# A change to a kernel

A Trainium2 kernel in raw Bass. Each change is traced through the code before it is run; then its result is given, and at the end why.

## The inputs

From the reference program:

~~~python
D_MODEL = 2048
BATCH = 1
SEQ = 512
DEPTH = 1
SB_HEADS = 8
SB_HEAD_DIM = 128
SB_WIDTH = SB_HEADS * SB_HEAD_DIM
SB_BLOCK = 128
HG_HEADS = 8
HG_KEY_DIM = 128
HG_VAL_DIM = 128
HG_K_WIDTH = HG_HEADS * HG_KEY_DIM
HG_V_WIDTH = HG_HEADS * HG_VAL_DIM
HG_CHUNK = 64
IN_COLS = 3 * SB_WIDTH + 2 * HG_K_WIDTH + 2 * HG_V_WIDTH + 2 * D_MODEL
D_FF = 5632
CONV_WIDTH = 3
EPS = 1e-6
kernel_name = "hybrid_stickbreaking_hgrn2_convffn"
_drawn_inputs = setup_inputs
def setup_inputs(seed: int = 0) -> dict:
    key = jax.random.key(seed)
    ks = jax.random.split(key, 16)
    f32 = jnp.float32
    nrm = lambda k, shape, s: jax.random.normal(k, shape, f32) * s
    return {
        "x": nrm(ks[0], (BATCH, SEQ, D_MODEL), 1.0),
        "g_mix": 1.0 + nrm(ks[1], (DEPTH, D_MODEL), 0.02),
        "w_in": nrm(ks[2], (DEPTH, D_MODEL, IN_COLS), D_MODEL ** -0.5),
        "g_q": 1.0 + nrm(ks[3], (DEPTH, SB_HEAD_DIM), 0.02),
        "g_k": 1.0 + nrm(ks[4], (DEPTH, SB_HEAD_DIM), 0.02),
        "lb_logits": nrm(ks[5], (DEPTH + 1, HG_K_WIDTH), 0.5),
        "g_hg_out": 1.0 + nrm(ks[6], (DEPTH, HG_VAL_DIM), 0.02),
        "p_a": nrm(ks[7], (DEPTH, SB_WIDTH, D_MODEL), SB_WIDTH ** -0.5),
        "p_b": nrm(ks[8], (DEPTH, HG_V_WIDTH, D_MODEL), HG_V_WIDTH ** -0.5),
        "w_o": nrm(ks[9], (DEPTH, D_MODEL, D_MODEL), D_MODEL ** -0.5),
        "g_ffn": 1.0 + nrm(ks[10], (DEPTH, D_MODEL), 0.02),
        "w_up": nrm(ks[11], (DEPTH, D_MODEL, 2 * D_FF), D_MODEL ** -0.5),
        "conv_w": nrm(ks[12], (DEPTH, CONV_WIDTH, 2 * D_FF), CONV_WIDTH ** -0.5),
        "conv_b": nrm(ks[13], (DEPTH, 2 * D_FF), 0.02),
        "w_down": nrm(ks[14], (DEPTH, D_FF, D_MODEL), D_FF ** -0.5),
    }
def setup_inputs(seed=0):
    import zlib
    import numpy as np
    out = dict(_drawn_inputs(seed))
    spreads = {}
    factors = {'g_mix': 4.102,
     'g_q': 28.393,
     'g_k': 26.674,
     'lb_logits': 2.908,
     'g_hg_out': 8.0,
     'g_ffn': 13.263,
     'conv_b': 13.085}
    for name, (base, spread) in spreads.items():
        noise = np.random.default_rng([zlib.crc32(name.encode()), seed]).standard_normal(out[name].shape)
        drawn = base * np.exp(spread * noise) if base else spread * noise
        out[name] = __import__('jax').numpy.asarray(drawn.astype(out[name].dtype))
    for name, factor in factors.items():
        out[name] = (out[name] * factor).astype(out[name].dtype)
    return out
~~~

## The kernel

This version passes the check below. Parts that the changes do not touch are left out, as marked.

~~~python
import numpy as np
import concourse.bass as bass
from concourse import mybir
F32 = mybir.dt.float32
F32R = mybir.dt.float32r
I32 = mybir.dt.int32
ALU = mybir.AluOpType
ACT = mybir.ActivationFunctionType
P = 128
SEQ = 512
DM = 2048
KT = DM // P
# ... lines 13 to 42 left out
KP = KT // 2
# ... lines 44 to 46 left out
WC = 7 * P
GROUPS_F = [[0, 1]] + [list(range(4 * g + 2, 4 * g + 6)) for g in range(10)] + [[FT - 2, FT - 1]]
STAGES, END_STAGES, END = 2, 8, 168
LAST = 2
# ... lines 51 to 57 left out
        slots += [("up", f, kp) for kp in range(KP)]
        if 2 <= f < 6:
            slots += [("down", [whole(c, 0), whole(c + 1, 0)]) for c in range(4 * (f - 2), 4 * (f - 1), 2)]
        elif f >= 6:
            slots += [("down", [whole(c, (f - 2) // 4)]) for c in range((f - 2) % 4 * 4, (f - 2) % 4 * 4 + 4)]
    def pair(c):
        nonlocal d
        d += 2
        return [("down", [(c, d - 2, GROUPS_F[10], True, False)]),
                ("down", [(c, d - 2, GROUPS_F[11], False, True), (c + 1, d - 1, GROUPS_F[11], True, False)]),
                ("down", [(c + 1, d - 1, GROUPS_F[10], False, True)])]
    slots += pair(8)
    slots += [("down", [whole(c, 11), whole(c + 1, 11)]) for c in range(0, 8, 2)]
    return slots + pair(10) + pair(12) + pair(14)
TABLE = feed_forward_slots()
SLOTS = len(TABLE)
# ... lines 74 to 79 stand in the diff
assert SLOTS == 528 and TABLE[LOOP0] == ("up", 6, 0) and TABLE[LOOP_END] == ("up", 38, 0)
DOWNS = sorted((d, c) for t in TABLE if t[0] == "down" for c, d, _, _, last in t[1] if last)
assert END == min(part[1] for t in TABLE[START_F[-1] + CYCLE:] for part in t[1])
assert [d for d, c in DOWNS] == list(range((len(GROUPS_F) - 1) * KT + 8))
S4, A12, A22, A11, S1, S3, S2 = range(7)
B21, B22, B11, T1, T3, T2, T4 = range(7)
PRODUCTS = [(A11, B11, 0, 0), (S2, T2, 0, 1), (A12, B21, 1, 0), (S4, B22, 1, 1),
            (A22, T4, 2, 0), (S1, T1, 2, 1), (S3, T3, 3, 0)]
DVE_STEPS4 = 7
TILES_G = HEADS * HEAD_TILES
TILES2 = TILES_G + GATES
TILES3 = TILES2 + 2 * KT
ROW = [0, 512, 896, 1152, 1280]
P_MIX, P_FFN, P_CONV = 0, KT, 2 * KT
P_LB0 = P_CONV + 2 * FT * 4
P_LB1 = P_LB0 + HEADS
P_GQ = P_LB1 + HEADS
P_GK, P_GH = P_GQ + 1, P_GQ + 2
# ... lines 98 to 105 stand in the diff
    def did(self, ins):
        ins.then_inc(self.sem, 1)
        self.n += 1
    def wait(self, back=0):
        self.eng.wait_ge(self.sem, self.base + (self.n - back))
def build_program(nc, x_t, wstream, wgates, wslots, wfirst, params, out_t):
    gates_dram = nc.dram_tensor("gates_scratch", (KT, 2, P, SEQ), F32, kind="Internal").ap()
    sums_dram = nc.dram_tensor("sums_scratch", (NGATE + NPRE, P, WC), F32, kind="Internal").ap()
    base = (nc.sbuf_base + 63) // 64 * 64
    T = SEQ * 4
    def sb(name, cols, at, dt=F32):
        return nc.alloc_sbuf_tensor_at(name, [P, cols], dt, offset=base + at)
    w_raw = [sb(f"w_raw{j}", UC, 8 * UC * j) for j in range(WSLOTS)]
    w_lo = [sb(f"w_lo{j}", UC, 8 * UC * j, F32R) for j in range(WSLOTS)]
    w_hi = [sb(f"w_hi{j}", UC, 8 * UC * j + 4 * UC, F32R) for j in range(WSLOTS)]
    R1 = 12 * WSLOTS * UC
# ... lines 122 to 219 left out
    sem = nc.alloc_semaphore
# ... lines 221 to 227 left out
    u_hi_ready, u_ready, x_sq_ready = sem("u_hi_ready"), sem("u_ready"), sem("x_sq_ready")
    sumsq_ready, rms_sum, rms_ms, rms_rs, rms_step = (
        sem(n) for n in ("sumsq_ready", "rms_sum", "rms_ms", "rms_rs", "rms_step"))
    lb_exp, lb_max = sem("lb_exp"), sem("lb_max")
    sq_hi_ready, sq_ready, ssq_done, ms_ready, rs_ready = (
        sem("sq_hi_ready"), sem("sq_ready"), sem("ssq_done"), sem("ms_ready"), sem("rs_ready"))
    qk_ready, vt_done, vt_ready = sem("qk_ready"), sem("vt_done"), sem("vt_ready")
    z_done, z_masked, log1p_ready, sp_ready = sem("z_done"), sem("z_masked"), sem("log1p_ready"), sem("sp_ready")
    sp_hi_ready, sp_lo_ready, c_done, prob_ready = (
        sem("sp_hi_ready"), sem("sp_lo_ready"), sem("c_done"), sem("prob_ready"))
    mix_done, sig_ready, silu_done = sem("mix_done"), sem("sig_ready"), sem("silu_done")
    xl_ready, lev_done, sel_ready, cross_ready = (
        sem("xl_ready"), sem("lev_done"), sem("sel_ready"), sem("cross_ready"))
    yb_ready = sem("yb_ready")
    prod_ready, prod_hi_ready, prod_lo_ready = sem("prod_ready"), sem("prod_hi_ready"), sem("prod_lo_ready")
    u_raw_ready, gt_step, gt_ready, t_hi_ready, t_kp_ready = (
        sem("u_raw_ready"), sem("gt_step"), sem("gt_ready"), sem("t_hi_ready"), sem("t_kp_ready"))
    gw_step, gw_sums, gp1_ready, gate_step = sem("gw_step"), sem("gw_sums"), sem("gp1_ready"), sem("gate_step")
    sums_step = [sem(f"sums_step{j}") for j in range(4)]
    gate_stored = [sem(f"gate_stored{j}") for j in range(2)]
    y_hi_ready, y_ready = sem("y_hi_ready"), sem("y_ready")
    gate_in = [sem(f"gate_in{j}") for j in range(2)]
    gate_sig, m_raw_ready, m_hi_ready, m_ready = (
        sem("gate_sig"), sem("m_raw_ready"), sem("m_hi_ready"), sem("m_ready"))
    xr_in = [sem(f"xr_in{j}") for j in range(2)]
    h_stored = [sem(f"h_stored{j}") for j in range(2)]
    h_sq_ready, v_raw_ready, t_step, t_ready, v_hi_ready, v_ready = (
        sem("h_sq_ready"), sem("v_raw_ready"), sem("t_step"), sem("t_ready"), sem("v_hi_ready"), sem("v_ready"))
    w4_in = [sem(f"w4_in{j}") for j in range(RING)]
    w4_step, w4_sums, w4_hi_ready, w4_ready, slot_done = (
        sem("w4_step"), sem("w4_sums"), sem("w4_hi_ready"), sem("w4_ready"), sem("slot_done"))
    p1_ready, up_out, first_out, a_ready, dve4_step = (
        sem("p1_ready"), sem("up_out"), sem("first_out"), sem("a_ready"), sem("dve4_step"))
    pad_ready, conv_start, conv_ready, silu_ready = (
        sem("pad_ready"), sem("conv_start"), sem("conv_ready"), sem("silu_ready"))
    s_raw_ready, s_hi_ready, s_ready = sem("s_raw_ready"), sem("s_hi_ready"), sem("s_ready")
    down_out = sem("down_out")
# ... lines 265 to 277 left out
        at_ = LOOP0 + c
# ... lines 279 to 283 left out
    def summed(n):
        return isinstance(n, int) and n < NPRE
# ... lines 286 to 318 left out
    with nc.Block() as block:
        @block.sync
        def _(sp_):
            def load_unit(n, slot):
                sp_.dma_start(w_raw[slot][:, :], wstream[n, :, :]
                              if isinstance(n, int) else wstream[bass.ds(n, 1), :, :]
                              .rearrange("o p c -> (o p) c")).then_inc(w_in_slot[slot], 16)
            def load_slot(n, ring):
                sp_.dma_start(w4_raw[ring][:, 0:SC], wslots[n, :, :]
                              if isinstance(n, int) else wslots[bass.ds(n, 1), :, :]
                              .rearrange("o p c -> (o p) c")).then_inc(w4_in[ring], 16)
            XC = KT * SEQ // 8
            sp_.dma_start(par[:, :], params).then_inc(par_in, 16)
            load_unit(0, 0)
            for e in range(8):
                sp_.dma_start(x_in[:, e * XC:(e + 1) * XC], x_t[:, e * XC:(e + 1) * XC]).then_inc(x_arrived[e], 16)
                if e == 2:
                    load_unit(1, 1)
            load_unit(2, 2)
            load_unit(3, 3)
            with sp_.Fori(1, START_P // WSLOTS) as r:
                for slot in range(WSLOTS):
                    sp_.wait_ge(unit_done, r * WSLOTS + (slot + 1))
                    load_unit(r * WSLOTS + slot, slot)
            sp_.wait_ge(sums_step[3], 16 * NGATE)
            for j in range(PAIR_SLOTS):
                n = START_P + j
                sp_.wait_ge(unit_done, n + 1)
                if j % 2 == 0:
                    sp_.dma_start(w_raw[n % WSLOTS][:, 0:WC], sums_dram[j // 2, :, :]).then_inc(w_in_slot[n % WSLOTS], 16)
                else:
                    sp_.dma_start(w_raw[n % WSLOTS][:, 0:SC], wgates[j // 2, :, :]).then_inc(w_in_slot[n % WSLOTS], 16)
            with sp_.Fori(START2 // WSLOTS, START4 // WSLOTS) as r:
                for slot in range(WSLOTS):
                    sp_.wait_ge(unit_done, r * WSLOTS + (slot + 1))
                    load_unit(r * WSLOTS + (slot - PAIR_SLOTS), slot)
            sp_.wait_ge(sums_step[3], 16 * (NGATE + NPRE))
            for n in range(NPRE):
                if n < RING:
                    sp_.wait_ge(unit_done, WSLOTS + START4 - WSLOTS + min(n, WSLOTS - 1) + 1)
                else:
                    sp_.wait_ge(slot_done, n - RING + 1)
                sp_.dma_start(w4_raw[n % RING][:, :], sums_dram[NGATE + n, :, :]).then_inc(w4_in[n % RING], 16)
            with sp_.Fori(NPRE // RING, SLOTS // RING) as r:
                for ring in range(RING):
                    sp_.wait_ge(slot_done, r * RING + (ring + 1 - RING))
                    load_slot(r * RING + ring, ring)
            _, c = DOWNS[-LAST]
            d = max(d for d, c_ in DOWNS[:-LAST] if c_ >= c)
            for e in range(d + 1 - STAGES, d + 1):
                _, done, value = stage_of(e)
                sp_.wait_ge(done, value)
            sp_.wait_ge(slot_done, SLOTS - RING)
            sp_.dma_start(part_sum[:, :], out_t[:, c * SEQ:]).then_inc(part_sum_in, 16)
            sp_.wait_ge(last_ready, 1)
            sp_.dma_start(out_t[:, c * SEQ:(c + 1) * SEQ], last_out[:, 0:SEQ]).then_inc(last_stored, 16)
            for half in range(2):
                at_ = SEQ + HALF * half
                sp_.wait_ge(last_ready, 2 + half)
                sp_.dma_start(out_t[:, c * SEQ + at_:c * SEQ + at_ + HALF],
                              last_out[:, at_:at_ + HALF]).then_inc(last_stored, 16)
            sp_.wait_ge(last_stored, 16 * 3)
        @block.gpsimd
        def _(pool):
# ... lines 383 to 390 left out
            step(pool.memset(nmask[:, :], MASKED))
            step(pool.affine_select(out=ident[:, :], in_=ones[:, :], compare_op=ALU.is_equal, fill=0.0,
                                    base=0, pattern=[[-1, P]], channel_multiplier=1))
            step(pool.affine_select(out=ntri[:, :], in_=nones[:, :], compare_op=ALU.is_ge, fill=0.0,
                                    base=0, pattern=[[-1, P]], channel_multiplier=1))
            step(pool.affine_select(out=nmask[:, :], in_=nmask[:, :], compare_op=ALU.is_ge, fill=0.0,
                                    base=0, pattern=[[-1, P]], channel_multiplier=1))
            for L in range(LEVELS):
                m, g = 1 << L, 64 >> L
                mv = lmask[:, L * 64:(L + 1) * 64].rearrange("p (j r) -> p j r", j=g)
                ov = ones[:, 0:64].rearrange("p (j r) -> p j r", j=g)
                step(pool.affine_select(out=mv, in_=ov, compare_op=ALU.is_ge, fill=0.0,
                                        base=0, pattern=[[-2 * m, g], [0, m]], channel_multiplier=1))
                step(pool.affine_select(out=mv, in_=mv, compare_op=ALU.is_ge, fill=0.0,
                                        base=m - 1, pattern=[[2 * m, g], [0, m]], channel_multiplier=-1))
            pool.sem_inc(const_ready, 1)
            def first_sums(stage_, batch):
# ... lines 408 to 413 stand in the diff
                        pool.dma_start(sums_dram[n, :, :], wfirst[n, :, :]).then_inc(sums_step[0], 16)
                    if stage_ == 1:
                        pool.dma_start(at_(S1, 2), at_(A22, 2), accum_op=ALU.add).then_inc(sums_step[1], 16)
                    if stage_ == 2:
                        pool.dma_start(at_(S2), at_(S1), accum_op=ALU.add).then_inc(sums_step[2], 16)
                    if stage_ == 3:
                        pool.dma_start(at_(S4), at_(S2), accum_op=ALU.add).then_inc(sums_step[3], 16)
            batches = (NGATE + NPRE) // BATCH
            for turn in range(batches + 3):
                if turn < HEADS:
                    pool.wait_ge(unit_done, WSLOTS + turn * HEAD_UNITS + 10)
                for stage_ in range(3, -1, -1):
                    if 0 <= turn - stage_ < batches:
                        first_sums(stage_, turn - stage_)
            def load_gates(c, j):
                src = gates_dram[c, :, :, :] if isinstance(c, int) else \
                    gates_dram[bass.ds(c, 1), :, :, :].rearrange("o a p c -> (o a) p c")
                pool.dma_start(g_in[j][:, :].rearrange("p (a c) -> p a c", a=2),
                               src.rearrange("a p c -> p a c")).then_inc(gate_in[j], 16)
            for g in range(GATES):
                if g == GATES - 2:
                    for j in range(2):
                        pool.wait_ge(gate_stored[j], 16 * 2)
                    pool.wait_ge(unit_done, gate_unit(GATE_PAIRS - 1) - 1)
                    for j in range(2):
# ... lines 439 to 463 left out
            for d, c in DOWNS[:-LAST]:
                buf, done, _ = stage_of(d)
                pool.wait_ge(down_out, GROUP + d + 1)
                pool.dma_start(out_t[:, c * SEQ:(c + 1) * SEQ], buf[:, :], accum_op=ALU.add).then_inc(done, 16)
                while seen < (d if d < END else d - END_STAGES + 2):
                    _, done, value = stage_of(seen)
                    pool.wait_ge(done, value)
                    pool.sem_inc(stage_free, 1)
                    seen += 1
            for d in range(seen, len(DOWNS) - LAST):
                _, done, value = stage_of(d)
                pool.wait_ge(done, value)
        @block.scalar
        def _(act):
# ... lines 478 to 517 left out
            def inv_sqrt_start(ready, value, done):
# ... lines 519 to 521 left out
                act.activation(rs[:, :], rs[:, :], ACT.Exp, scale=-0.5).then_inc(done, 1)
# ... lines 523 to 526 left out
            def head_steps(i, hh, p):
                def per(a, b):
                    return i * (HEADS_PER_BODY * a) + (hh * a + b)
# ... lines 530 to 571 left out
                        ins = act.activation(S[:, b * SEQ + b * P:(b + 1) * SEQ], Z[b][:, b * P:SEQ], ACT.Exp)
                    ins.then_inc(prob_ready, 1)
                    tile_ready(3)
                    act.activation(pre[:, :], pre[:, :], ACT.Sigmoid).then_inc(sig_ready, 1)
                    tile_ready(4)
                    act.activation(rs[:, :], qn[:, :], ACT.Sigmoid).then_inc(sig_ready, 1)
                if p == 10 + 3 * late:
                    act.wait_ge(mix_done, per(2, 1))
                    act.activation(cols(y_raw, per(1, 0)), misc_a[:, :], ACT.Copy).then_inc(act_step, 1)
                    steps.n += 1
                if p == 12 + late:
                    act.wait_ge(vt_done, per(2, 2))
                    act.activation(v_tok[:, :], misc_b[:, :], ACT.Copy).then_inc(vt_ready, 1)
                    act.wait_ge(prod_ready, per(2, 2))
                    act.activation(prod_hi[:, :], prod[:, :], ACT.Copy).then_inc(prod_hi_ready, 1)
                if p == 13 + late:
# ... lines 588 to 605 stand in the diff
                    for p in range(HEAD_UNITS):
                        split_ahead(0, i, BODY1, hh * HEAD_UNITS + p)
                        if not (isinstance(i, int) and hh == 0):
                            head_steps(i, hh - 1, HEAD_UNITS + p)
                        head_steps(i, hh, p)
            phase1_body(0)
            first = steps.n
            with act.Fori(1, HEADS // HEADS_PER_BODY) as i:
                steps.base, steps.n = (i - 1) * ACT_STEPS1, first
                phase1_body(i)
                assert steps.n == first + ACT_STEPS1, steps.n - first
            steps.base, steps.n = 0, first + (HEADS // HEADS_PER_BODY - 1) * ACT_STEPS1
            def gate_hi(j):
                n = START_P + j
                if j % 2 == 0:
                    act.wait_ge(w_in_slot[n % WSLOTS], 16 * (n // WSLOTS + 1))
# ... lines 622 to 630 left out
            def high_sums(kp):
                act.wait_ge(gt_ready, kp + 1)
                act.activation(t_hi[kp][:, :], t_raw[:, :], ACT.Copy).then_inc(t_hi_ready, 1)
# ... lines 634 to 640 left out
                act.activation(y_hi[:, c * YC:(c + 1) * YC], y_raw[:, c * YC:(c + 1) * YC],
                               ACT.Copy).then_inc(y_hi_ready, 1)
            for u in range(2 * GATE_TILES):
                if u + LEAD < 2 * GATE_TILES:
                    split_ahead(START_G, 0, 0, u)
                else:
                    gate_hi(u + LEAD - 2 * GATE_TILES)
                if u == 0:
                    load_tables(EXP_LN_SET)
                head_steps(HEADS // HEADS_PER_BODY, -1, HEAD_UNITS + u)
                if u in T_UNITS:
                    high_sums(T_UNITS.index(u))
            for j in range(PAIR_SLOTS):
                if j > 0 and j % KP == 0:
                    gate_p1(j // KP - 1)
                if j + LEAD < PAIR_SLOTS:
# ... lines 657 to 662 stand in the diff
            load_tables(SIGMOID_SET)
            with act.Fori(0, KT // 2) as i:
                for c in range(2):
                    for p in range(2):
                        split_ahead(START2, i, 2 * 2, 2 * c + p)
                        if p == 0:
                            act.wait_ge(gate_in[c], i * 16 + 16)
                            act.activation(g_in[c][:, :], g_in[c][:, :], ACT.Sigmoid).then_inc(gate_sig, 1)
                        if p == 1:
                            act.wait_ge(m_raw_ready, i * 2 + (c + 1))
                            act.activation(cols(m_hi, i * 2 + c), cols(m_raw, i * 2 + c),
                                           ACT.Copy).then_inc(m_hi_ready, 1)
            def tile3(c):
                i = c // 2
                act.wait_ge(tile_out, 2 + TILES3 + c + 1)
                if c % 2 == 0 and i >= 3:
# ... lines 679 to 745 left out
            def position(n):
# ... lines 747 to 798 left out
                if f == FT - 1:
# ... lines 800 to 808 left out
                    if q > CYCLE:
                        for c, d, _, _, last in TABLE[n - 1][1]:
# ... lines 811 to 820 left out
        def _(dve):
# ... lines 822 to 859 left out
            steps.did(dve.tensor_tensor(x_sq[:, 0:XC], x_sq[:, 0:XC], x_sq[:, XC:2 * XC], ALU.add))
            split_lo(3, 3)
            dve.wait_ge(x_sq_ready, 4)
            steps.did(dve.tensor_tensor(x_sq[:, 2 * XC:3 * XC], x_sq[:, 2 * XC:3 * XC],
                                        x_sq[:, 3 * XC:4 * XC], ALU.add))
            split_lo(4, 0)
            steps.wait()
            steps.did(dve.tensor_tensor(x_sq[:, 0:XC], x_sq[:, 0:XC], x_sq[:, 2 * XC:3 * XC], ALU.add))
            steps.wait()
            steps.did(dve.tensor_tensor(x_sq[:, 0:XC // 2], x_sq[:, 0:XC // 2], x_sq[:, XC // 2:XC], ALU.add))
            steps.wait()
            dve.tensor_tensor(sq[:, :], x_sq[:, 0:SEQ], x_sq[:, SEQ:2 * SEQ], ALU.add).then_inc(sumsq_ready, 1)
            dve.wait_ge(lb_exp, 1)
            steps.did(dve.tensor_tensor(lb[:, 2 * HEADS:3 * HEADS], lb[:, 0:HEADS], lb[:, HEADS:2 * HEADS], ALU.add))
# ... lines 874 to 878 left out
            steps.did(dve.tensor_scalar(lb[:, HEADS:2 * HEADS], lb[:, 0:HEADS], -1.0, 1.0, ALU.mult, ALU.add))
            STEPS0 = steps.n
            def mean_square(psum, width, done):
                dve.tensor_scalar(ms[:, :], psum[:, :], 1.0 / width, EPS, ALU.mult, ALU.add).then_inc(done, 1)
            def newton(st, out):
# ... lines 884 to 887 left out
                st.did(dve.tensor_scalar(tmp[:, :], tmp[:, :], -0.5, 1.5, ALU.mult, ALU.add))
# ... lines 889 to 918 left out
            def select(rnd):
                for L in ROUND[rnd]:
                    m, g = 1 << L, 64 >> L
                    zb, at_ = LEVEL_AT[L]
                    mask = lmask[:, L * 64:(L + 1) * 64].rearrange("p (j r) -> p j r", j=g) \
                        .bitcast(I32).unsqueeze(1).broadcast_to((P, NB, g, m))
                    data = Z[zb][:, at_:at_ + 256].rearrange("p (b j r) -> p b j r", b=NB, j=g)
                    ins = dve.copy_predicated(diagonal(m), mask, data)
                    if rnd == 0 or L != ROUND[rnd][-1]:
                        steps.did(ins)
                        steps.wait()
                        dve.memset(wait_cell[:, :], 0.0)
                if rnd == 0:
                    mask = ident[:, :].bitcast(I32).unsqueeze(1).broadcast_to((P, NB, P))
                    ins = dve.copy_predicated(diagonal(0), mask,
                                              Z[2][:, :].rearrange("p (b t) -> p b t", b=NB))
                ins.then_inc(sel_ready, 1)
            def head_steps(i, hh, p):
                def per(a, b):
                    return i * (HEADS_PER_BODY * a) + (hh * a + b)
# ... lines 939 to 971 left out
                if p in SUMSQ[late]:
                    k = SUMSQ[late][p]
# ... lines 974 to 984 left out
                if p == 6 + 3 * late:
                    dve.wait_ge(z_done, per(1, 1))
                    for b in range(NB):
                        ins = dve.tensor_tensor(Z[b][:, b * P:(b + 1) * P], Z[b][:, b * P:(b + 1) * P],
                                                mask[:, :], ALU.add)
                    ins.then_inc(z_masked, 1)
                if p == 7 + 3 * late:
# ... lines 992 to 994 left out
                    for b in range(NB):
                        ins = dve.scalar_tensor_tensor(out=sp[:, ROW[b]:ROW[b + 1]], in0=Z[b][:, b * P:SEQ],
                                                       scalar=0.0, in1=za[:, ROW[b]:ROW[b + 1]],
                                                       op0=ALU.max, op1=ALU.add)
# ... lines 999 to 1006 left out
                if p == 10 + 2 * late:
                    dve.wait_ge(sig_ready, per(3, 1))
                    steps.did(dve.tensor_scalar(pre[:, :], pre[:, :], col(lb, per(1, HEADS)),
                                                col(lb, per(1, 0)), ALU.mult, ALU.add))
# ... lines 1011 to 1013 left out
                    steps.did(dve.tensor_scalar(kn[:, :], pre[:, :], -1.0, 1.0, ALU.mult, ALU.add))
                    steps.wait()
                    dve.wait_ge(silu_done, per(2, 1))
                if p == 11 + late:
                    take(5, v_in[:, :])
                    dve.tensor_tensor(prod[:, 0:SEQ], qn[:, :], kn[:, :], ALU.mult).then_inc(prod_ready, 1)
                    level(0)
                    level(1)
                if p == 12 + late:
                    dve.wait_ge(prod_hi_ready, per(1, 1))
                    dve.tensor_tensor(prod_lo[:, :], prod[:, :], prod_hi[:, :].bitcast(F32),
                                      ALU.subtract).then_inc(prod_lo_ready, 1)
                    level(2)
                    level(3)
                    dve.sem_inc(xl_ready, 1)
                if p == 13 + late:
                    take(6, og[:, :])
# ... lines 1031 to 1041 stand in the diff
                    steps.did(dve.tensor_tensor(cq[:, 0:P], qn[:, P:2 * P], pre[:, P:2 * P], ALU.mult))
                    steps.did(dve.tensor_tensor(kc[:, 0:3 * P], kn[:, 0:3 * P], suf[:, 0:3 * P], ALU.mult))
                    steps.wait(2)
                    steps.did(dve.tensor_scalar(cq[:, 4 * P:5 * P], cq[:, 5 * P:6 * P],
                                                pre[:, 3 * P - 1:3 * P], None, ALU.mult))
                    steps.did(dve.tensor_scalar(cq[:, P:2 * P], cq[:, 3 * P:4 * P],
                                                pre[:, 2 * P - 1:2 * P], None, ALU.mult))
# ... lines 1049 to 1061 stand in the diff
                    dve.wait_ge(silu_done, per(2, 2))
                    dve.tensor_tensor(yb, yb, og[:, :], ALU.mult).then_inc(yb_ready, 1)
            def phase1_body(i):
                for hh in range(HEADS_PER_BODY):
                    for p in range(HEAD_UNITS):
                        split_ahead(0, i, BODY1, hh * HEAD_UNITS + p)
                        if not (isinstance(i, int) and hh == 0):
                            head_steps(i, hh - 1, HEAD_UNITS + p)
                        head_steps(i, hh, p)
            phase1_body(0)
            first = steps.n
            with dve.Fori(1, HEADS // HEADS_PER_BODY) as i:
                steps.base, steps.n = (i - 1) * DVE_STEPS1, first
                phase1_body(i)
                assert steps.n == first + DVE_STEPS1, steps.n - first
            steps.base, steps.n = 0, first + (HEADS // HEADS_PER_BODY - 1) * DVE_STEPS1
# ... lines 1078 to 1083 left out
            def u_whole(kp):
                if kp == 0:
                    dve.wait_ge(mix_done, 2 * HEADS)
                if kp == 2:
                    dve.wait_ge(ssq_done, 3 * HEADS)
                at_ = 2 * kp * SEQ
                dve.tensor_tensor(u_raw[kp][:, :], u_hi[:, at_:at_ + 2 * SEQ].bitcast(F32),
                                  u_lo[:, at_:at_ + 2 * SEQ].bitcast(F32), ALU.add).then_inc(u_raw_ready, 1)
            def u_sums(kp):
                u = u_raw[kp]
                dve.wait_ge(u_raw_ready, kp + 1)
                dve.wait_ge(t_kp_ready, kp)
                dve.tensor_tensor(part(t_raw, 0), part(u, 1), part(u, 0), ALU.subtract).then_inc(gt_step, 1)
                dve.tensor_tensor(part(t_raw, 1), part(u, 3), part(u, 1), ALU.subtract)
                dve.wait_ge(gt_step, 2 * kp + 1)
                dve.tensor_tensor(part(t_raw, 2), part(u, 3), part(t_raw, 0), ALU.subtract).then_inc(gt_step, 1)
                dve.wait_ge(gt_step, 2 * kp + 2)
                dve.tensor_tensor(part(t_raw, 3), part(u, 2), part(t_raw, 2), ALU.subtract).then_inc(gt_ready, 1)
            def low_sums(kp):
                dve.wait_ge(t_hi_ready, kp + 1)
                dve.tensor_tensor(t_lo[kp][:, :], t_raw[:, :], t_hi[kp][:, :].bitcast(F32),
                                  ALU.subtract).then_inc(t_kp_ready, 1)
            def gate_sums(j):
# ... lines 1107 to 1109 left out
                dve.tensor_tensor(blocks(w, S1, 2).rearrange("p (a c) -> p a c", a=2),
                                  blocks(w, 0).unsqueeze(1).broadcast_to((P, 2, P)),
                                  blocks(w, A22, 2).rearrange("p (a c) -> p a c", a=2),
                                  ALU.add).then_inc(gw_step, 1)
                dve.wait_ge(gw_step, u * 2 + 1)
                dve.tensor_tensor(blocks(w, S2), blocks(w, S1), blocks(w, A11), ALU.add).then_inc(gw_step, 1)
                dve.wait_ge(gw_step, u * 2 + 2)
                dve.tensor_tensor(blocks(w, S4), blocks(w, A12), blocks(w, S2), ALU.add).then_inc(gw_sums, 1)
# ... lines 1118 to 1122 left out
            def gate_pair(k, q):
                b0, done = gate_bank(k), 5 * k
                stores = 16 * ((GATE_TILES + 2 * k) // 2)
                if q == 0:
# ... lines 1127 to 1129 left out
                    dve.wait_ge(gate_step, done + 1)
# ... lines 1131 to 1134 left out
                if q == 1:
                    dve.wait_ge(gate_stored[1], stores)
                    dve.wait_ge(gate_step, done + 2)
                    dve.tensor_tensor(g_out[1][:, :].rearrange("p (a c) -> p a c", a=2),
                                      gv_sum[:, :].unsqueeze(1).broadcast_to((P, 2, HALF)),
                                      bank[b0 + 2][:, :].rearrange("p (a c) -> p a c", a=2), ALU.add).then_inc(gate_step, 1)
                if q == 2:
                    dve.wait_ge(gate_stored[0], stores)
                    dve.wait_ge(gate_step, done + 3)
                    dve.tensor_tensor(g_out[0][:, :], bank[b0 + 1][:, :], gg_sum[:, :], ALU.add).then_inc(gate_step, 1)
                if q > 2:
                    dve.wait_ge(gate_step, done + (5, 4)[q - 3])
# ... lines 1147 to 1151 left out
                dve.tensor_tensor(y_lo[:, c * YC:(c + 1) * YC], y_raw[:, c * YC:(c + 1) * YC],
                                  y_hi[:, c * YC:(c + 1) * YC].bitcast(F32), ALU.subtract).then_inc(y_ready, 1)
            for u in range(2 * GATE_TILES):
                if u + LEAD < 2 * GATE_TILES:
                    split_ahead(START_G, 0, 0, u)
                if u == 2 * GATE_TILES - 2:
                    gate_lo(0)
                if u == 2 * GATE_TILES - 1:
                    gate_sums(1)
                head_steps(HEADS // HEADS_PER_BODY, -1, HEAD_UNITS + u)
                if u % 2 == 1:
                    gate_tile(u // 2)
                if u in T_UNITS:
                    kp = T_UNITS.index(u)
                    u_whole(kp)
                    if kp > 0:
# ... lines 1168 to 1174 stand in the diff
                if j + 1 < PAIR_SLOTS:
                    gate_lo(j + 1)
                else:
# ... lines 1178 to 1183 stand in the diff
                    y_low(1)
            split_lo(START2 + 1, (START2 + 1) % WSLOTS)
            y_low(2)
            y_low(3)
            for q in range(5):
                gate_pair(GATE_PAIRS - 1, q)
            step2 = steps.n
            with dve.Fori(0, KT // 2) as i:
                for c in range(2):
                    for p in range(2):
                        split_ahead(START2, i, 2 * 2, 2 * c + p)
                        g = g_in[c][:, p * SEQ:(p + 1) * SEQ]
                        if p == 0:
                            dve.wait_ge(gate_sig, i * 2 + (c + 1))
                        dve.wait_ge(unit_done, i * 4 + (WSLOTS + START2 + 2 * c + p + 1))
                        dve.tensor_tensor((tmp, og)[p][:, :], bank[BANKS2[2 * c + p]][:, :], g,
                                          ALU.mult).then_inc(tile_out, 1)
                        if p == 1:
                            mr = cols(m_raw, i * 2 + c)
                            dve.wait_ge(tile_out, i * 4 + (2 + TILES2 + 2 * c + 2))
                            dve.tensor_tensor(mr, tmp[:, :], og[:, :], ALU.add).then_inc(m_raw_ready, 1)
# ... lines 1205 to 1211 left out
            def tile3(c):
                j, i = c % 2, c // 2
                done = START3 + 2 * c + 2 if i < KP - 1 else START4 - 1 + j
# ... lines 1215 to 1217 left out
                dve.wait_ge(unit_done, WSLOTS + done)
                dve.tensor_tensor(hb[j][:, :], bank[BANKS3[j]][:, :], xr[j][:, :], ALU.add).then_inc(tile_out, 1)
                dve.wait_ge(h_sq_ready, c + 1)
                steps.wait()
                steps.did(dve.tensor_tensor(og[:, :], og[:, :], sq[:, :], ALU.add))
# ... lines 1223 to 1239 left out
            def sums(n):
# ... lines 1241 to 1246 left out
                dve.tensor_tensor(blocks(w, S1, 2).rearrange("p (a c) -> p a c", a=2),
                                  blocks(w, 0).unsqueeze(1).broadcast_to((P, 2, P)),
                                  blocks(w, A22, 2).rearrange("p (a c) -> p a c", a=2),
                                  ALU.add).then_inc(w4_step, 1)
                dve.wait_ge(w4_step, u * 2 + 1)
                dve.tensor_tensor(blocks(w, S2), blocks(w, S1), blocks(w, A11), ALU.add).then_inc(w4_step, 1)
                dve.wait_ge(w4_step, u * 2 + 2)
                dve.tensor_tensor(blocks(w, S4), blocks(w, A12), blocks(w, S2), ALU.add).then_inc(w4_sums, 1)
# ... lines 1255 to 1292 left out
            def take_up(n, f):
# ... lines 1294 to 1296 left out
                dve.tensor_tensor(a_pad[1][:, PAD:PAD + SEQ].rearrange("p (a c) -> p a c", a=2),
                                  v_sum[:, :].unsqueeze(1).broadcast_to((P, 2, HALF)),
                                  bank[b0 + 2][:, :].rearrange("p (a c) -> p a c", a=2), ALU.add).then_inc(dve4_step, 1)
                dve.wait_ge(dve4_step, fn * DVE_STEPS4 + 3)
                dve.tensor_tensor(a_pad[0][:, PAD:PAD + SEQ], bank[b0 + 1][:, :], g_sum[:, :],
                                  ALU.add).then_inc(first_out if f == 1 else up_out, 1)
# ... lines 1303 to 1313 left out
            def conv_tap(n, f, which, tap):
# ... lines 1315 to 1321 left out
                ins = dve.scalar_tensor_tensor(out=y[:, :], in0=a_pad[which][:, PAD - 2 + tap:PAD - 2 + tap + SEQ],
                                               scalar=col(par, at_ + tap), in1=y[:, :], op0=ALU.mult, op1=ALU.add)
# ... lines 1324 to 1426 left out
            dve.tensor_tensor(last_out[:, 0:SEQ], bank[GROUP + DOWNS[-2][0] % GROUP][:, :], part_sum[:, 0:SEQ],
                              ALU.add).then_inc(last_ready, 1)
            for half in range(2):
# ... lines 1430 to 1434 left out
                dve.tensor_tensor(last_out[:, SEQ + at_:SEQ + at_ + HALF],
                                  bank[half][:, 0:HALF],
                                  part_sum[:, SEQ + at_:SEQ + at_ + HALF], ALU.add).then_inc(last_ready, 1)
        @block.tensor
        def _(pe):
# ... lines 1440 to 1465 left out
            def mix(out):
# ... lines 1467 to 1470 left out
                ins.then_inc(mix_done, 1)
# ... lines 1472 to 1487 left out
            def head_steps(i, hh, p):
                def per(a, b):
                    return i * (HEADS_PER_BODY * a) + (hh * a + b)
# ... lines 1491 to 1495 left out
                if p in SUMSQ[late]:
                    pe.wait_ge(sq_ready, nth(SUMSQ[late][p]))
# ... lines 1498 to 1508 left out
                    to_tokens()
                if p == 9 + 3 * late:
                    pe.wait_ge(sp_lo_ready, per(1, 1))
                    for b in range(NB):
                        for b2 in range(b, NB):
                            for part in (sp_hi, sp_lo):
                                ins = nc.tensor.matmul(Z[b][:, b2 * P:SEQ],
                                                       (ntri_r if b2 == b else nones_r)[:, :],
                                                       part[:, ROW[b2]:ROW[b2 + 1]],
                                                       start=False, stop=True, skip_group_check=True)
                    ins.then_inc(c_done, 1)
                if p == 10 + 3 * late:
                    pe.wait_ge(prob_ready, per(1, 1))
                    pe.wait_ge(vt_ready, per(2, 1))
                    mix(misc_a)
# ... lines 1524 to 1530 stand in the diff
                        nc.tensor.matmul(Z[2][:, :], ones_r[:, :], part[:, 0:SEQ],
                                         start=part is prod_hi, stop=part is prod_lo)
                    for part in (prod_hi, prod_lo):
# ... lines 1534 to 1540 stand in the diff
                    nc.tensor.matmul(Z[3][:, 0:2 * P], kc[:, P:2 * P], cq[:, 3 * P:5 * P], start=True, stop=True)
# ... lines 1542 to 1548 stand in the diff
                    mix(misc_b)
            def phase1_body(i):
                for hh in range(HEADS_PER_BODY):
                    late = isinstance(i, int) and hh == 0
                    for p in range(HEAD_UNITS):
                        t, half = divmod(p, 2)
                        if half == 0 and not (late and t in (2, 3)):
                            pe.wait_ge(tile_out, i * (HEADS_PER_BODY * HEAD_TILES) + (hh * HEAD_TILES + t + 1))
                        unit(i * BODY1 + (hh * HEAD_UNITS + p), (hh * HEAD_UNITS + p) % WSLOTS,
                             t if late and t < 4 else (hh * HEAD_TILES + t) % 2,
                             u_hi, u_lo, UK * half, half == 0, half == 1,
                             u_ready if late and p < 2 else None, 1, sum_x if late and p == 4 else None)
                        if not late:
                            head_steps(i, hh - 1, HEAD_UNITS + p)
                        head_steps(i, hh, p)
            phase1_body(0)
# ... lines 1565 to 1616 left out
            def up_slot(n):
                _, f, kp = entry(n)
# ... lines 1619 to 1726 left out
def kernel(x, g_mix, w_in, g_q, g_k, lb_logits, g_hg_out, p_a, p_b, w_o, g_ffn, w_up, conv_w, conv_b, w_down):
# ... lines 1728 to 1738 left out
    arrays = {
# ... lines 1740 to 1743 left out
        "wfirst": whole_slots(np.concatenate([gates[::2], wslots[:NPRE]])),
# ... lines 1745 to 1752 left out
~~~

## The check

Each version is built for the chip and then run in the instruction-level simulator with its race detector on. The run must end, and the outputs must be finite and agree with the reference within bounds. A version can fail by a data race, a semaphore race, a deadlock, NaN or inf, wrong values, a read of memory that it has not written, or a refusal by the build. The simulator fills memory that was never written with NaN and refuses most reads of bytes that still belong to an earlier tile. The race detector takes semaphore waits and drains, with what follows from them, as order. Queue order serves between TensorE's matmuls and transposes, except in the row-tile case below; on another engine it does not order a compute instruction's write after an earlier compute instruction's read, whatever the distance. It also counts as data races, when nothing orders them, two engines on one PSUM bank and 32-partition quadrant, reads included; two matmuls from different row tiles of one tiling mode into one bank and quadrant; and two Pool instructions in which different Q7 cores both read or both write the same 16 partitions, the cores being counted from each operand's start partition. A wait on an engine's compute instruction covers its earlier compute instructions. Most reads of SBUF or PSUM bytes last written under another tensor's name are refused, padding included.

## Change 1, to the kernel above

~~~diff
--- before.py
+++ after.py
@@ -74,6 +74,7 @@
 LOOP0, BODY, LOOPS = 56, 96, 4
 LOOP_END = LOOP0 + LOOPS * BODY
 NPRE, NGATE, BATCH = 24, PAIR_SLOTS // 2, 12
+AT_ONCE = 3
 UPS = [sum(t[0] == "up" for t in TABLE[NPRE:n]) for n in range(SLOTS + 1)]
 START_F = [TABLE.index(("up", f, 0)) for f in range(FT)]
 assert [t[1] for t in TABLE[:NPRE]] == [f for f in range(3) for _ in range(KP)] and NPRE % RING == 0
@@ -98,8 +99,8 @@
 NPAR = P_GQ + 3
 EXP_LN_SET, SIGMOID_SET = 6, 2
 DVE_STEPS1, ACT_STEPS1 = 108, 18
-SUMSQ = [{2: "q", 4: "k", 20: "out"}, {6: "q", 7: "k", 21: "out"}]
-T_UNITS = [4, 5, 8, 9, 10, 11, 12, 13]
+SUMSQ = [{2: "q", 4: "k", 21: "out"}, {6: "q", 7: "k", 21: "out"}]
+T_UNITS = [5, 6, 8, 10, 11, 12, 14]
 class Steps:
     def __init__(self, eng, sem):
         self.eng, self.sem, self.base, self.n = eng, sem, 0, 0
@@ -408,6 +409,8 @@
                 if stage_ > 0:
                     pool.wait_ge(sums_step[stage_ - 1], 16 * BATCH * (batch + 1))
                 for n in range(batch * BATCH, (batch + 1) * BATCH):
+                    if n >= AT_ONCE:
+                        pool.wait_ge(sums_step[stage_], 16 * (n + 1 - AT_ONCE))
                     def at_(j, k=1):
                         return sums_dram[n, :, j * P:(j + k) * P]
                     if stage_ == 0:
@@ -588,18 +591,18 @@
                     tile_ready(6)
                     act.wait_ge(silu_done, per(2, 1))
                     act.activation(rs[:, :], og[:, :], ACT.Sigmoid).then_inc(sig_ready, 1)
-                if p == 15 + late:
+                if p == 16 + late:
                     act.wait_ge(lev_done, per(2, 2))
                     act.activation(S[:, P:SEQ], Z[2][:, 0:3 * P], ACT.Copy)
                     act.activation(S[:, SEQ + 2 * P:2 * SEQ], Z[3][:, 0:2 * P], ACT.Copy)
                     act.activation(S[:, 2 * SEQ + 3 * P:3 * SEQ], Z[3][:, 2 * P:3 * P],
                                    ACT.Copy).then_inc(cross_ready, 1)
-                if p == 17 + late:
+                if p == 18 + late:
                     act.wait_ge(mix_done, per(2, 2))
                     act.activation(cols(y_raw, per(1, HEADS)), misc_b[:, :], ACT.Copy)
-                if p == 19 + late:
+                if p == 20:
                     squares_of(misc_b[:, :])
-                if p == 20 + late:
+                if p == 21:
                     inv_sqrt_start(ms_ready, nth("out"), rs_ready)
             def phase1_body(i):
                 for hh in range(HEADS_PER_BODY):
@@ -657,6 +660,8 @@
                     gate_hi(j + LEAD)
                 else:
                     split_ahead(START_P, 0, 0, j)
+                if j == 2:
+                    high_sums(KP - 1)
                 if j > PAIR_SLOTS - KP and j % 2 == 1:
                     y_high((j - (PAIR_SLOTS - KP)) // 2)
             gate_p1(GATE_PAIRS - 1)
@@ -1031,11 +1036,8 @@
                     level(4)
                     level(5)
                 if p == 14 + late:
-                    dve.wait_ge(lev_done, per(2, 1))
-                    dve.wait_ge(mix_done, per(2, 1))
                     dve.wait_ge(sig_ready, per(3, 3))
                     dve.tensor_tensor(og[:, :], og[:, :], rs[:, :], ALU.mult).then_inc(silu_done, 1)
-                    select(0)
                     level(6)
                     steps.did(dve.tensor_tensor(cq[:, 3 * P:4 * P], qn[:, 2 * P:3 * P], pre[:, 2 * P:3 * P], ALU.mult))
                     steps.did(dve.tensor_tensor(cq[:, 5 * P:6 * P], qn[:, 3 * P:4 * P], pre[:, 3 * P:4 * P], ALU.mult))
@@ -1049,13 +1051,18 @@
                     steps.wait()
                     dve.tensor_scalar(cq[:, 2 * P:3 * P], cq[:, 4 * P:5 * P],
                                       pre[:, 2 * P - 1:2 * P], None, ALU.mult).then_inc(xl_ready, 1)
-                if p == 16 + late:
+                if p == 14 + 2 * late:
+                    dve.wait_ge(mix_done, per(2, 1))
+                    dve.wait_ge(lev_done, per(2, 1))
+                    dve.memset(wait_cell[:, :], 0.0)
+                    select(0)
+                if p == 17 + late:
                     dve.wait_ge(lev_done, per(2, 2))
                     dve.memset(wait_cell[:, :], 0.0)
                     select(1)
-                if p == 19 + late:
+                if p == 20:
                     squares_lo("out")
-                if p == 21 + late:
+                if p == 23:
                     yb = cols(y_raw, per(1, HEADS))
                     steps.did(normed("out", yb, col(par, P_GH)))
                     steps.wait()
@@ -1168,7 +1175,7 @@
                         low_sums(kp - 1)
                     u_sums(kp)
                 if u == T_UNITS[-1] + 1:
-                    low_sums(KP - 1)
+                    low_sums(KP - 2)
             for j in range(PAIR_SLOTS):
                 if j + 2 < PAIR_SLOTS and j % 2 == 1:
                     gate_sums(j + 2)
@@ -1178,6 +1185,12 @@
                     split_lo(START2, START2 % WSLOTS)
                 if j >= KP and j % KP < 5:
                     gate_pair(j // KP - 1, j % KP)
+                if j == 0:
+                    u_whole(KP - 1)
+                if j == 2:
+                    u_sums(KP - 1)
+                if j == 4:
+                    low_sums(KP - 1)
                 if j == PAIR_SLOTS - 5:
                     y_low(0)
                 if j == PAIR_SLOTS - 2:
@@ -1524,7 +1537,7 @@
                 if p == 12 + late:
                     pe.wait_ge(tile_out, per(HEAD_TILES, 2 + 5 + 1))
                     to_tokens()
-                if p == 13 + late:
+                if p == 13 + 2 * late:
                     pe.wait_ge(xl_ready, per(2, 1))
                     pe.wait_ge(prod_lo_ready, per(1, 1))
                     for part in (prod_hi, prod_lo):
@@ -1534,7 +1547,7 @@
                         nc.tensor.matmul(Z[0][:, 0:NP - SEQ], ones_r[:, :], part[:, SEQ:NP],
                                          start=part is prod_hi, stop=part is prod_lo)
                     levels(0).then_inc(lev_done, 1)
-                if p == 15 + late:
+                if p == 16 + late:
                     pe.wait_ge(xl_ready, per(2, 2))
                     pe.wait_ge(sel_ready, per(2, 1))
                     nc.tensor.matmul(Z[2][:, 0:3 * P], kc[:, 0:P], cq[:, 0:3 * P], start=True, stop=True)
@@ -1542,7 +1555,7 @@
                     nc.tensor.matmul(Z[3][:, 2 * P:3 * P], kc[:, 2 * P:3 * P], cq[:, 5 * P:6 * P],
                                      start=True, stop=True)
                     levels(1).then_inc(lev_done, 1)
-                if p == 17 + late:
+                if p == 18 + late:
                     pe.wait_ge(sel_ready, per(2, 2))
                     pe.wait_ge(cross_ready, per(1, 1))
                     pe.wait_ge(vt_ready, per(2, 2))
~~~

### Trace

1. The hunks in order.
- `AT_ONCE = 3`: new constant.
- `SUMSQ` early "out" moves from 20 to 21; `T_UNITS` drops from eight entries to seven, `[5, 6, 8, 10, 11, 12, 14]`.
- Pool `first_sums`: new `pool.wait_ge(sums_step[stage_], 16 * (n + 1 - AT_ONCE))` before each DMA on `sums_dram` with `n >= AT_ONCE`.
- ACT `head_steps`: copies of `Z[2]`, `Z[3]` into `S` move to `16 + late`; the `misc_b` copy to `18 + late`; `squares_of` to 20; `inv_sqrt_start` to 21.
- ACT pair loop: `high_sums(KP - 1)` at `j == 2` (`gt_ready`, `t_hi`, `t_raw`, `t_hi_ready`).
- DVE: the waits on `lev_done` and `mix_done` and `select(0)` move to `14 + 2 * late`, with a new `wait_cell` memset; `select(1)` to `17 + late`; `squares_lo` to 20; `normed("out")` to 23.
- DVE: `low_sums(KP - 2)` after the last T unit; `u_whole`, `u_sums`, `low_sums` of `KP - 1` move to `j` = 0, 2, 4.
- PE: `levels(0)` block to `13 + 2 * late`, `levels(1)` block to `16 + late`, `mix(misc_b)` to `18 + late`.

2. Counts on `sums_step`. `NPRE` is 24 and `BATCH` is 12. `PAIR_SLOTS` is defined in lines left out, so `NGATE` is not printed; `batches = (NGATE + NPRE) // BATCH` is at least 2 in any case. Each stage issues one DMA per `n`, each ending in `.then_inc(sums_step[stage_], 16)`, so all DMAs of a stage share one semaphore. The waits that existed before are `pool.wait_ge(sums_step[stage_ - 1], 16 * BATCH * (batch + 1))`, `sp_.wait_ge(sums_step[3], 16 * NGATE)` and `16 * (NGATE + NPRE)`. For batch 0 the first is 192, the total of twelve DMAs.

3. The new wait, run for turn 0, stage 0, batch 0.
- n = 0, 1, 2: no wait; three DMAs are issued back to back, 48 increments in all.
- n = 3: wait for `16 * (3 + 1 - 3)` = 16, with DMAs 0, 1, 2 issued and none waited on.
- n = 4: wait for 32, with DMAs 0 to 3 issued, total 64.
- n = 11: wait for 144, with DMAs 0 to 10 issued, total 176.
- batch 1, n = 12: turn 1 runs stage 1 first, whose wait for 192 on `sums_step[0]` has already passed, so the wait for 160 is met at once. At n = 15 the wait is 208 with DMAs 12 to 14 in flight, total 240.
- last n, N - 1: wait for `16 * (N - 3)` with N - 1 DMAs issued.

Can the wait hang? The value is always 32 below the total already issued, so it is reached. No deadlock arises here.

4. Which increments meet the wait for 16 at n = 3? The Trainium skill, "DMA: Bandwidth & Descriptors", states that on the GpSimd queue all 16 engines each post their own +1, that they finish independently, and that with two DMAs in flight on one semaphore a wait for a multiple of 16 can be filled by the later DMA's early completions. Three DMAs stand unordered on `sums_step[0]`. The value 16 can come from DMA 0 alone, from DMA 2 alone, or from a mix such as 6 + 5 + 5. No wait lies between the three issues: the `if n >= AT_ONCE` guard skips n = 0, 1, 2, and the `unit_done` wait sits before the whole turn. This matches "a wait that different increments can meet", and it holds on every schedule because the three issues always precede the wait with nothing between them.

5. Does data depend on that wait? Of `sums_dram`, each `n` touches only `sums_dram[n, :, ...]`. Stage 1 on slot n follows stage 0 through the full-batch wait of 192, which is unchanged. At that wait in turn 1, stage 0 of batch 1 has not been issued, since `range(3, -1, -1)` puts higher stages first, so 192 is the full count issued. The memory accesses stay ordered; the fault is in the semaphore value alone. Stages 1 to 3 repeat the same pattern at their own n = 3.

6. Early heads (`late` = 0) across engines. PE at 13 waits `xl_ready` per(2, 1), raised by DVE at 12, and raises `lev_done`. DVE at 14 runs `level(6)` and the `cq`, `kc` products, raises `xl_ready`, then waits `mix_done` per(2, 1) and `lev_done` per(2, 1) before `select(0)`, which reads `Z` and raises `sel_ready`. PE at 16 waits `xl_ready` per(2, 2) and `sel_ready` per(2, 1) before it overwrites `Z[2]`, `Z[3]`. ACT at 16 and DVE at 17 both wait `lev_done` per(2, 2). PE at 18 waits `sel_ready` per(2, 2) and `cross_ready`. Every producer sits at the same or a lower p than its consumer.

7. Late head (`late` = 1). DVE raises `xl_ready` at 13 and 15. PE runs `levels(0)` at 15, DVE `select(0)` at 16, PE `levels(1)` at 17, ACT copies at 17, DVE `select(1)` at 18, PE `mix` at 19, ACT copy of `misc_b` at 19, squares at 20 on ACT and DVE, PE sum at 21, `inv_sqrt_start` at 21, `normed` at 23. The order of increments on each of `xl_ready`, `lev_done` and `sel_ready` within a head is kept.

8. Waits that left the block at `14 + late`. `level(6)` and the `cq`, `kc` writes now run without the waits on `lev_done` per(2, 1) and `mix_done` per(2, 1). Does `level(6)` write a buffer that PE's `levels(0)` still reads? Both bodies are in lines left out, so this stays open as a possible data race. The previous head's PE reads of `cq` and `kc` are covered by DVE's wait on `lev_done` per(2, 2) in that head. This point lies at unit 14 of head 0 or later; the Pool wait of step 4 follows `unit_done >= WSLOTS + 10`, which is earlier.

9. Overlap with the next head. `HEAD_UNITS` is left out; the printed order runs `head_steps(i, hh - 1, HEAD_UNITS + p)` before `head_steps(i, hh, p)`. Moving "out" steps to 20, 21 and 23 shifts them against the next head's "q" and "k" steps on `sq_ready`, `ms_ready`, `rs`. The counting function `nth` is left out, so no finding is taken from this.

10. `wait_cell` memset: a legal DVE write to SBUF. Its neighbours are other memsets of the same cell on DVE, and `select(0)` has `steps.did(ins)` and `steps.wait()` between the new one and the next. It calls no `steps.did`, so `DVE_STEPS1` = 108 still matches, and `select(0)` is still called once a head.

11. T units. KT = 16, KP = 8. kp = 0 to 6 run at the seven units; `low_sums(kp - 1)` covers 0 to 5; `low_sums(6)` runs at u = 15, which needs `2 * GATE_TILES` of at least 16, a constant left out. `u_whole(7)` raises `u_raw_ready` to 8; `u_sums(7)` waits for 8 and `t_kp_ready >= 7`, raised by `low_sums(6)`; ACT `high_sums(7)` waits `gt_ready >= 8`; `low_sums(7)` waits `t_hi_ready >= 8`. PE's wait on `t_kp_ready` for kp = 7 is not printed. The printed counts agree.

12. Weighing. The wait `sums_step[0] >= 16` with three unordered DMAs on that semaphore is present on every schedule and is reached in turn 0, just after unit 10 of head 0. The open questions of steps 8, 9 and 11 are only possible and come later. The run is expected to stop there on a semaphore race; a pass would need the detector to accept a partial count on a shared DMA semaphore.

Verdict before the run: it fails with a semaphore race (chance of passing: 22 in 100).

### Result

The version failed with a semaphore race.

~~~text
SemaphoreRace: Pool (I-700) waits for semaphore $165 sums_step0 >= 16, which can be met by Pool (I-696) (incremented it to 16) and also by Pool (I-698) (incremented it to 48): on hardware the wait may pass after either.
~~~

## Trying a fix

Step 4 found this fault: at n = 3 the wait `sums_step0 >= 16` (I-700) can be met by I-696 or I-698, since three DMAs are unordered. A repair must wait only for every DMA issued so far, once per `AT_ONCE` DMAs, which keeps the bound of three.

~~~diff
--- before.py
+++ after.py
@@ -410,6 +410,6 @@
                     pool.wait_ge(sums_step[stage_ - 1], 16 * BATCH * (batch + 1))
                 for n in range(batch * BATCH, (batch + 1) * BATCH):
-                    if n >= AT_ONCE:
-                        pool.wait_ge(sums_step[stage_], 16 * (n + 1 - AT_ONCE))
+                    if n > 0 and n % AT_ONCE == 0:
+                        pool.wait_ge(sums_step[stage_], 16 * n)
                     def at_(j, k=1):
                         return sums_dram[n, :, j * P:(j + k) * P]
~~~

At n = 3, 6, 9 and so on, exactly n DMAs of the stage have been issued, so `16 * n` is the full count and every later increment follows the wait. All four stages share the line. The value is always reachable. The batch waits remain full counts. What remains is the risk from the moved head steps: `level(6)` without its former waits, and the last T unit, which rest on left-out lines. Chance of passing: 77 in 100.

The patched version passed the check.

The run confirms that waiting at every third DMA for all DMAs issued so far in the stage satisfies the check, though the patched version was not run on a chip. The patch cures the fault for the check and keeps at most three DMAs in flight per stage. It gives up the sliding window: all three must land before the next is issued. The try's "must" was too strict: a semaphore for each of the three DMAs in flight, with the batch waits adapted to them, would also make each wait a full count and would keep the window. No run tested the moved head steps alone.

## Why change 1 failed

The rule comes from the message and agrees with the Trainium skill, "DMA: Bandwidth & Descriptors": each of 16 engines posts its own +1, so with several DMAs in flight on one semaphore a partial count names no DMA. The shared `.then_inc` lines also stand in the passing kernel, where Pool waited only for `16 * BATCH * (batch + 1)`, the total issued so far in that stage.

On a chip the wait could pass early, but it only throttles: the DMA behind it touches `sums_dram[n]` alone (stage 0 also reads the input `wfirst[n]`), ordered by the full-batch waits, so no data harm follows (not run).

On a chip. Only the checker objects to this; by the code and the pages no harm to the result on a chip follows (not run).

The trace in hindsight. Step 4 decided it, on the counts of step 3. Step 5 holds.

Step 8 has one unsupported claim: the Pool wait after `unit_done >= WSLOTS + 10` "is earlier". Only its release is earlier; nothing printed orders that wait before DVE's unit 14 of head 0. Step 12 repeats this in "come later".

Steps 8, 9 and 11 left doubts that rested on left-out lines (`level`, `levels`, `nth`, `GATE_TILES`, PE's `t_kp_ready` wait). The patch changes none of those lines and the patched version passes, so these doubts are settled for the check, not for a chip.

To carry over. When a change adds a wait to limit how many DMAs are in flight, compare its value with the total already issued on that semaphore: a value below the total and above the count already known to have landed, with unordered DMAs sharing the semaphore, can be met by different increments. Waiting for the whole total once per group of DMAs makes each wait a full count.
